# A change to a kernel

A Trainium2 kernel in raw Bass. Each change is traced through the code before it is run; then its result is given, and at the end why.

## The inputs

From the reference program:

~~~python
D_MODEL = 1024
BATCH = 1
SEQ = 1024
DEPTH = 2
A_HEADS = 8
A_HEAD_DIM = 64
A_WIDTH = A_HEADS * A_HEAD_DIM
DILATED_PATTERNS = ((128, 1), (512, 4), (2048, 16))
A_HALF_STEPS = 64
A_BLOCK = 64
REL_BUCKETS = 32
REL_MAX_DISTANCE = 1024
B_HEADS = 4
B_KEY_DIM = 128
B_VAL_DIM = 256
B_K_WIDTH = B_HEADS * B_KEY_DIM
B_V_WIDTH = B_HEADS * B_VAL_DIM
B_GATE_RANK = 16
B_GATE_NORMALIZER = 16.0
C_HEADS = 12
C_HEAD_DIM = 128
C_WIDTH = C_HEADS * C_HEAD_DIM
MIX_WIDTH = A_WIDTH + B_V_WIDTH
AB_IN_WIDTH = 3 * A_WIDTH + 2 * B_K_WIDTH + B_V_WIDTH + 2 * B_GATE_RANK + MIX_WIDTH
C_IN_WIDTH = 5 * C_WIDTH
CHUNK = 32
N_EVEN = (DEPTH + 1) // 2
N_ODD = DEPTH // 2
NORM_EPS = 1e-5
DEEPNORM_ALPHA = (2 * DEPTH) ** 0.25
DEEPNORM_BETA = (8 * DEPTH) ** -0.25
DEPTH_2 = 1
GRID_W = 64
CTX_LEN = 256
CHUNK_2 = 64
CONV_W = 5
POOL_WINDOWS = (2, 4, 8, 16)
POOL_DIM = D_MODEL // 4
POOL_GROUP = POOL_DIM // len(POOL_WINDOWS)
SSD_DIM = 3 * D_MODEL // 8
SSD_HEAD_DIM = 64
EPS = 1e-6
def setup_inputs(seed=0):
    out = dict(first_inputs(seed))
    for name, value in second_inputs(seed + 1).items():
        if name != "x":
            out[name + "_2"] = value
    return out
def setup_inputs(seed=0):
    import zlib
    import numpy as np
    out = dict(_drawn_inputs(seed))
    spreads = {}
    factors = {'gla_gate_up': 2.981,
     'gla_gate_bias': 6.769,
     'gla_norm': 8.0,
     'hgrn_lower_bounds': 8.0,
     'hgrn_norm': 8.0,
     'rel_bias': 8.0,
     'ctx_2': 5.227,
     'c_ctx_2': 7.363,
     'norm1_g_2': 3.071,
     'norm2_g_2': 5.32,
     'pool_scale_2': 6.87,
     'ssd_conv_b_2': 8.0,
     'ssd_d_2': 200.0,
     'ssd_norm_g_2': 5.53,
     'gdn_norm_g_2': 8.0}
    for name, (base, spread) in spreads.items():
        noise = np.random.default_rng([zlib.crc32(name.encode()), seed]).standard_normal(out[name].shape)
        drawn = base * np.exp(spread * noise) if base else spread * noise
        out[name] = __import__('jax').numpy.asarray(drawn.astype(out[name].dtype))
    for name, factor in factors.items():
        out[name] = (out[name] * factor).astype(out[name].dtype)
    return out
~~~

## The kernel

This version passes the check below. Parts that the changes do not touch are left out, as marked.

~~~python
from contextlib import ExitStack
import numpy as np
import concourse.bass as bass
from concourse import mybir
F32 = mybir.dt.float32
I32 = mybir.dt.int32
U32 = mybir.dt.uint32
ALU = mybir.AluOpType
ACT = mybir.ActivationFunctionType
AX_X = mybir.AxisListType.X
P = 128
D = 1024
KB = D // P
SEQ = 1024
BANK = 512
def wait(eng, sem, value):
    if not isinstance(value, int) or value > 0:
        eng.wait_ge(sem, value)
# ... lines 19 to 37 left out
        sb = lambda n, s, d=F32: ctx.enter_context(nc.sbuf_tensor(f"{tag}_{n}", s, d))
        sem = own_semaphores(nc, ctx, tag)
# ... lines 40 to 74 left out
CHANNEL, TOKEN = "channel", "token"
class Job:
    def __init__(self, kind, acts, tokens, weights, col, width, units, dst):
        self.kind, self.acts, self.tokens, self.weights = kind, acts, tokens, weights
        self.col, self.width, self.units, self.dst = col, width, units, dst
        if kind == CHANNEL:
            self.rows = min(width, P)
            self.blocks = width // self.rows
            self.span = min(tokens, BANK)
            self.fills = self.blocks * (tokens // self.span)
            self.staged = self.blocks * tokens
        else:
            self.rows = min(tokens, P)
            tiles = tokens // self.rows
            self.per = min(BANK // width, tiles)
            self.fills = tiles // self.per
            self.staged = tiles * width
def walk(eng, jobs, unit):
    u, f, before = 0, 0, 0
# ... lines 94 to 108 left out
def project(nc, tag, jobs):
    W = max(j.width for j in jobs)
    with ExitStack() as ctx:
        sb = lambda n, s, d=F32: ctx.enter_context(nc.sbuf_tensor(f"{tag}_{n}", s, d))
        sem = own_semaphores(nc, ctx, tag)
# ... lines 114 to 121 left out
        def _(sp):
            def load(job, i, u, f, before, column):
                if u >= 2:
                    sp.wait_ge(filled, 2 * job.fills * i + before)
                src = job.weights.rearrange("(k p) n -> p k n", p=P)[:, :, bass.ds(job.col + column, job.width)]
                sp.dma_start(wbuf[u % 2][:, :, 0:job.width], src).then_inc(w_loaded[u % 2], 16)
# ... lines 128 to 168 left out
        def _(act):
            moves = move(act, 0, lambda o, x: act.activation(o, x, ACT.Copy), act_moved)
            def move_and_store(job, i, u, f, before, column):
# ... lines 172 to 175 left out
                if job.kind == CHANNEL:
                    out = job.dst[bass.ds(column, job.width), :].rearrange("(b p) t -> p b t", p=job.rows)
                    src = stage[u % 2][0:job.rows, 0:job.blocks * job.tokens].rearrange("p (b t) -> p b t", b=job.blocks)
                else:
                    out = job.dst[:, bass.ds(column, job.width)].rearrange("(n p) c -> p n c", p=job.rows)
                    src = stage[u % 2][0:job.rows, 0:job.tokens // job.rows * job.width].rearrange("p (n c) -> p n c", c=job.width)
                act.dma_start(out, src).then_inc(stored[u % 2], 16)
# ... lines 183 to 188 left out
class Background:
    def __init__(self, sb, sem, pbank, jobs, slots, ring, banks, stages, lead=0):
        W = max(j.width for j in jobs)
        self.ring, self.banks, self.stages, self.slots, self.lead = ring, banks, stages, lead + slots, lead
# ... lines 193 to 202 left out
        total = sum(self.count(f) * self.columns(f) for f in range(lead, len(self.fills)))
# ... lines 204 to 233 left out
    def store(self, sp, f):
        u, n = self.fills[f]
        job, c = self.units[u]
        src = self.stage[f % self.stages]
        sp.wait_ge(self.moved, f + 1)
        if job.kind == CHANNEL:
            b, s = n % job.blocks, n // job.blocks * job.span
            at = c * job.width + b * job.rows
            sp.dma_start(job.dst[at:at + job.rows, s:s + job.span], src[0:job.rows, 0:job.span]).then_inc(self.stored[f % self.stages], 16)
        else:
            first, tall = n * job.per * job.rows, job.per * job.rows
            out = job.dst[first:first + tall, c * job.width:(c + 1) * job.width].rearrange("(q p) c -> p q c", p=job.rows)
            sp.dma_start(out, src[0:job.rows, 0:job.per * job.width].rearrange("p (q c) -> p q c", c=job.width)).then_inc(self.stored[f % self.stages], 16)
# ... lines 247 to 282 left out
    def move(self, act, g):
        for f, end in enumerate(self.ended_in):
# ... lines 285 to 289 left out
            act.activation(self.stage[f % self.stages][0:job.rows, 0:m], self.ps[f % self.banks][0:job.rows, 0:m], ACT.Copy).then_inc(self.moved, 1)
# ... lines 291 to 303 left out
def projected_scan(nc, tag, heads, xT, w, bounds, out, gate_out, q_scale):
    PC = P // CH
    POINTS = PC + 1
    PAIRS = POINTS * PC
# ... lines 308 to 341 left out
    for j in range(heads):
        mine = [f for f, (b, _) in enumerate(fills) if blocks[b][5] == j]
# ... lines 344 to 348 left out
    LEAD = 6
    with ExitStack() as ctx:
        sb = lambda n, s, d=F32: ctx.enter_context(nc.sbuf_tensor(f"{tag}_{n}", s, d))
        sem = own_semaphores(nc, ctx, tag)
        pbank = lambda n: ctx.enter_context(nc.psum_tensor(f"{tag}_{n}", [P, BANK], F32))
# ... lines 354 to 386 left out
        ps_a = [pbank("ps_a0"), pbank("ps_a1")]
# ... lines 388 to 405 left out
        def _(sp):
            def load(b):
# ... lines 408 to 410 left out
                src = w.rearrange("(k p) n -> p k n", p=P)[:, :, col:col + width]
                sp.dma_start(ring[:, b % RING, :, 0:width], src).then_inc(w_loaded[b % RING], 16)
# ... lines 413 to 690 left out
        def _(act):
            def move(f):
# ... lines 693 to 703 left out
                elif kind == "v":
                    wait(act, out_done, 2 * TILES * (n - 1))
                    act.activation(v_in[:, n % 2, 2 * part:2 * part + 2, :], bank[:, :].rearrange("p (q c) -> p q c", q=2), ACT.Copy).then_inc(moved, 1)
                else:
                    s = 4 * n + part
                    wait(act, gate_stored[s % GATES], 16 * (s // GATES))
                    act.activation(gstage[:, s % GATES, :, :], bank[:, :].rearrange("p (q c) -> p q c", q=2), ACT.Copy).then_inc(moved, 1)
# ... lines 711 to 724 left out
            def move_keys(h, p):
                act.wait_ge(turned, carried(h, p) + 1)
                wait(act, upd_done, carried(h, max(0, p - 1)))
                act.activation(k_tok[:, p % 2, :, :], ps_a[(TILES * h + p) % 2][:, 0:2 * P].rearrange("p (d c) -> p d c", d=2), ACT.Copy).then_inc(ktok_done, 1)
            def move_out(g):
                act.wait_ge(out_done, g + 1)
                wait(act, stored[g % 2], 32 * (g // 2))
                act.activation(o_stage[:, g % 2, :, :], ps_a[g % 2][:, 2 * P:4 * P].rearrange("p (d c) -> p d c", d=2), ACT.Copy).then_inc(out_moved, 1)
# ... lines 733 to 766 left out
def close_layer(nc, tag, x, x_next, xT_next, o, gate, gain, w_out, ln_gain, ln_bias, V, alpha, attn=None, attn_heads=0):
    WO = o[0].shape[1]
    H = WO // V
    A = attn_heads * 64
# ... lines 771 to 776 left out
    with ExitStack() as ctx:
        sb = lambda n, s, d=F32: ctx.enter_context(nc.sbuf_tensor(f"{tag}_{n}", s, d))
        sem = own_semaphores(nc, ctx, tag)
        pbank = lambda n: ctx.enter_context(nc.psum_tensor(f"{tag}_{n}", [P, BANK], F32))
# ... lines 781 to 809 left out
        summed, squared, gated = sem("summed"), sem("squared"), sem("gated")
# ... lines 811 to 832 left out
        def _(sp):
            def load(i, b):
# ... lines 835 to 838 left out
                if attn is not None:
                    sp.dma_start(parts[:, :, :], attn[:, rows(i, b), :].rearrange("a p n -> p a n")).then_inc(loaded[b], 16)
# ... lines 841 to 844 left out
            for dst, src in ((gains, gain), (lng, ln_gain), (lnb, ln_bias)):
                sp.dma_start(dst[:, :], row_to_all(src, dst.shape[1])).then_inc(vec_loaded, 16)
# ... lines 847 to 860 left out
        def _(pool):
# ... lines 862 to 865 left out
            def front(i, b):
                n = 2 * i + b
                pool.wait_ge(loaded[b], 16 * LOADS * i + 16 * LOADS)
                pool.tensor_tensor(of[:, b, :], of[:, b, :], ob[:, :], ALU.add).then_inc(summed, 1)
# ... lines 870 to 884 left out
        def _(act):
            act.wait_ge(consts, 1)
            def front(i, b):
                n = 2 * i + b
                act.wait_ge(loaded[b], 16 * LOADS * i + 16 * LOADS)
                if attn is not None:
# ... lines 891 to 893 left out
                act.wait_ge(summed, n + 1)
# ... lines 895 to 900 left out
            def move_y(i, b):
                n = 2 * i + b
                for g in range(NB // 4):
                    act.wait_ge(y_turned, 3 * n + g + 1)
                    wait(act, z_made, n)
                    act.activation(yT[:, 4 * g:4 * g + 4, :], ps_y[g][:, :].rearrange("p (j c) -> p j c", j=4), ACT.Copy).then_inc(y_moved, 1)
            def move_x(i, b):
                for h in range(2):
                    act.wait_ge(x_turned, 4 * i + 2 * b + h + 1)
                    act.activation(xT_next[:, 4 * h:4 * h + 4, rows(i, b)],
                                   ps_x[h][:, :].rearrange("p (j c) -> p j c", j=4), ACT.Copy).then_inc(x_moved, 1)
# ... lines 912 to 960 left out
        def _(dve):
            dve.wait_ge(consts, 1)
            def front(i, b):
# ... lines 964 to 967 left out
                if attn is not None:
# ... lines 969 to 1033 left out
AH, AE = 8, 64
# ... lines 1035 to 1037 left out
VEC = 384
VPAD = 256
# ... lines 1040 to 1045 left out
def bucket_constant():
# ... lines 1047 to 1049 left out
    for n, dil in enumerate(DILATIONS):
# ... lines 1051 to 1063 left out
def bias_vectors(nc, tag, rel_bias, buckets, vectors, vpad):
    with ExitStack() as ctx:
        sb = lambda n, s, d=F32: ctx.enter_context(nc.sbuf_tensor(f"{tag}_{n}", s, d))
        sem = own_semaphores(nc, ctx, tag)
# ... lines 1068 to 1074 left out
        def _(sp):
# ... lines 1076 to 1078 left out
            for first in (0, VPAD, VPAD + SEQ, VPAD + SEQ + P):
                if first != VPAD:
                    sp.dma_start(vpad[first:first + P, :], zero[:, :]).then_inc(stored, 16)
            sp.dma_start(vpad[P:2 * P, :], zero[:, :]).then_inc(stored, 16)
            sp.wait_ge(moved, 3)
            sp.dma_start(vectors, vec[:, :]).then_inc(stored, 16)
# ... lines 1085 to 1088 left out
            dve.memset(rb[REL_BUCKETS:REL_BUCKETS + 1, :], 1.0).then_inc(zeroed, 1)
            for n in range(3):
                dve.wait_ge(made, n + 1)
                dve.tensor_scalar(vec[:, n * VEC:(n + 1) * VEC], ps[n][0:AH, 0:VEC], 8.0, None, ALU.mult).then_inc(moved, 1)
        @block.tensor
        def _(pe):
            pe.wait_ge(loaded, 32)
# ... lines 1096 to 1106 stand in the diff
        pbank = lambda n: ctx.enter_context(nc.psum_tensor(f"{tag}_{n}", [P, BANK], F32))
        q = sb("q", [P, 2, SEQ])
        k = sb("k", [P, 2, KP])
        v = sb("v", [P, 2, 9 + 12 + 8, P])
        tab = sb("tab", [P, 2, 2, TAB_W])
        ident = sb("ident", [P, P])
# ... lines 1113 to 1116 left out
        stage = sb("stage", [P, ST, PAIR])
        ps_s = [pbank(f"ps_s{h}") for h in range(2)]
        ps_t, ps_o = pbank("ps_t"), pbank("ps_o")
        LOADS = 2 + 6 + 12
        STORES = (1, 4, 1)
        loaded = [sem("loaded0"), sem("loaded1")]
# ... lines 1123 to 1130 stand in the diff
            return 3 + t % 2 if d == 1 else 5
        def wide(d):
            return P if d == 2 else 2 * P
        def queries(tile, d, t, rows):
            if d == 0:
                return tile[rows, t * P:(t + 1) * P]
# ... lines 1137 to 1150 left out
        def _(sp):
            def load(j):
                b = j % 2
                rows = slice(P * j, P * (j + 1))
                sp.dma_start(q[:, b, :], qT[rows, :]).then_inc(loaded[b], 16)
                sp.dma_start(k[:, b, VPAD:VPAD + SEQ], kT[rows, :]).then_inc(loaded[b], 16)
                sp.dma_start(v[:, b, 0:9, :], vpad[VPAD - STEP:VPAD - STEP + 9 * P, rows].rearrange("(j p) c -> p j c", p=P)).then_inc(loaded[b], 16)
                for r in range(4):
                    sp.dma_start(v[:, b, 9 + 3 * r:12 + 3 * r, :],
                                 vpad[:, rows].rearrange("(j p r) c -> r p j c", p=P, r=4)[r]).then_inc(loaded[b], 16)
                sp.dma_start(v[:, b, 21:29, :], vpad[VPAD:VPAD + SEQ, rows].rearrange("(p t) c -> p t c", t=TILES)).then_inc(loaded[b], 16)
                for h in range(2):
                    head = vectors[2 * j + h:2 * j + h + 1, :]
                    for n, (d, c0, c1) in enumerate(TABLES):
                        at = TAB_AT[n] + TAB_WIDTH[n]
                        src = bass.AP(head.tensor, head.offset + d * VEC + VEC - P + 1 - c1, [[1, P], [1, c1 - c0]])
                        sp.dma_start(tab[:, b, h, at - c1:at - c0], src).then_inc(loaded[b], 16)
            def store(j, d):
                cols = slice(PAIR * j, PAIR * (j + 1))
                sp.wait_ge(o_moved, ST * j + TILES * (d + 1))
                mine = stage[:, TILES * d:TILES * (d + 1), :]
                if d == 0:
                    sp.dma_start(attn[d, :, cols].rearrange("(t p) c -> p t c", p=P), mine).then_inc(stored[d], 16)
                elif d == 1:
                    for r in range(4):
                        sp.dma_start(attn[d, :, cols].rearrange("(h p r) c -> r p h c", p=P, r=4)[r],
# ... lines 1177 to 1182 stand in the diff
                    store(j, s // TILES)
                if s == ST - 1 and j + 2 < HEADS:
                    sp.wait_ge(o_made, ST * (j + 1))
                    load(j + 2)
            bg.begin(sp)
# ... lines 1188 to 1202 stand in the diff
        def _(pool):
            make_identity(pool, ident)
            for b in range(2):
# ... lines 1206 to 1211 stand in the diff
        def _(pe):
            def score(g):
                j, s = g // ST, g % ST
                b, d, t = j % 2, s // TILES, s % TILES
                if s == 0:
                    pe.wait_ge(loaded[b], 16 * LOADS * (j // 2 + 1))
# ... lines 1218 to 1223 left out
            def turn(g):
                s = g % ST
# ... lines 1226 to 1232 left out
            def values(g):
                j, s = g // ST, g % ST
                b, d, t = j % 2, s // TILES, s % TILES
                pe.wait_ge(p_moved, g + 1)
                wait(pe, o_moved, g)
                n = wide(d) // P
                for h in range(2):
                    for c in range(n):
# ... lines 1241 to 1246 stand in the diff
            score(0)
            score(1)
            for g in range(HEADS * ST):
                turn(g)
                if g + 2 < HEADS * ST:
# ... lines 1252 to 1257 stand in the diff
        def _(dve):
            def bias(g):
                j, s = g // ST, g % ST
                b, d, t = j % 2, s // TILES, s % TILES
                if s % TILES == 0:
                    wait(dve, stored[d], 16 * STORES[d] * j)
                dve.wait_ge(scored, g + 1)
                wait(dve, p_done, g - 1)
                at = TAB_AT[table_of(d, t)]
                for h in range(2):
                    dve.tensor_tensor_reduce(s_sb[:, s % 2, h, 0:wide(d)], ps_s[h][:, 0:wide(d)],
                                             tab[:, b, h, at:at + wide(d)][:, ::-1], 1.0, -3e38, ALU.add, ALU.max,
# ... lines 1270 to 1275 stand in the diff
            dve.wait_ge(consts, 1)
            for g in range(HEADS * ST):
                if g % ST == 0:
                    dve.wait_ge(loaded[g // ST % 2], 16 * LOADS * (g // ST // 2 + 1))
# ... lines 1280 to 1285 stand in the diff
        def _(act):
            def exps(g):
                s = g % ST
                d = s // TILES
                act.wait_ge(biased, g + 1)
                wait(act, p_turned, g - 1)
                for h in range(2):
                    last = act.activation(p_sb[:, s % 2, h, 0:wide(d)], s_sb[:, s % 2, h, 0:wide(d)], ACT.Exp,
                                          bias=shift[:, s % 2, h:h + 1], scale=0.125, accum_out=stage[:, s, P + 2 + h:P + 3 + h])
                last.then_inc(p_done, 1)
            def move(g):
                s = g % ST
                n = wide(s // TILES) // P
# ... lines 1299 to 1307 stand in the diff
                bg.move(act, LEAD + g)
            move(HEADS * ST - 1)
            bg.move(act, LEAD + HEADS * ST)
EPS2 = 1e-6
CTX = 256
ROWS2 = SEQ + CTX
GRID_W = 64
GRID_H = SEQ // GRID_W
RANK = 16
def low_rank_scan(nc, tag, heads, V, qT, kT, vals, lowT, up, gate_bias, out, g_scale, q_scale, jobs):
    PC = P // CH
    POINTS = PC + 1
    PAIRS = POINTS * PC
# ... lines 1321 to 1323 left out
    LEAD = 4
    C = heads * P
    with ExitStack() as ctx:
        sb = lambda n, s, d=F32: ctx.enter_context(nc.sbuf_tensor(f"{tag}_{n}", s, d))
        sem = own_semaphores(nc, ctx, tag)
        pbank = lambda n: ctx.enter_context(nc.psum_tensor(f"{tag}_{n}", [P, BANK], F32))
# ... lines 1330 to 1352 left out
        bg = Background(sb, sem, pbank, jobs, 3 * STEPS, 3, 3, 3, lead=LEAD)
# ... lines 1354 to 1359 left out
        def _(sp):
            def load_keys(h):
                rows = slice(P * h, P * (h + 1))
                wait(sp, q_done, 2 * h)
                sp.dma_start(q_in[:, :], qT[rows, :]).then_inc(q_loaded, 16)
                wait(sp, k_done, 2 * h)
                sp.dma_start(k_in[:, :], kT[rows, :]).then_inc(k_loaded, 16)
# ... lines 1367 to 1613 left out
        def _(act):
# ... lines 1615 to 1635 left out
            def move_keys(h, p):
                act.wait_ge(turned, carried(h, p) + 1)
                wait(act, upd_done, carried(h, max(0, p - 1)))
                act.activation(k_tok[:, p % 2, :, :], ps_k[:, 0:2 * P].rearrange("p (d c) -> p d c", d=2), ACT.Copy).then_inc(ktok_done, 1)
            def move_out(g):
                act.wait_ge(out_done, g + 1)
                wait(act, stored[g % 2], 32 * (g // 2))
                act.activation(o_stage[:, g % 2, :, :], ps_o[:, 0:2 * V].rearrange("p (d c) -> p d c", d=2), ACT.Copy).then_inc(out_moved, 1)
# ... lines 1644 to 1683 left out
def modulate(nc, tag, x, tokens, gain, ada, ada_bias, row, shift_at, scale_at, hT, hT_cols=None, h=None):
    T = tokens // P
    DEPTH = 4
    with ExitStack() as ctx:
        sb = lambda n, s, d=F32: ctx.enter_context(nc.sbuf_tensor(f"{tag}_{n}", s, d))
        sem = own_semaphores(nc, ctx, tag)
# ... lines 1690 to 1704 left out
        def _(sp):
# ... lines 1706 to 1711 left out
            for n, src in enumerate((gain, ada[row, scale_at:scale_at + D], ada_bias[scale_at:scale_at + D],
                                     ada[row, shift_at:shift_at + D], ada_bias[shift_at:shift_at + D])):
                sp.dma_start(vecs[:, n, :], row_to_all(src, D)).then_inc(vec_loaded, 16)
# ... lines 1715 to 1760 left out
        def _(act):
# ... lines 1762 to 1770 left out
            for t in range(T):
                if t + 1 < T:
                    norm(t + 1)
                for g in range(2):
                    act.wait_ge(turned, 2 * t + g + 1)
                    act.activation(hT[:, 4 * g:4 * g + 4, t * P:(t + 1) * P],
                                   ps[(2 * t + g) % 4][:, :].rearrange("p (j c) -> p j c", j=4), ACT.Copy).then_inc(moved, 1)
# ... lines 1778 to 1790 left out
EDGE = 8
def pool_branch(nc, tag, uT, pool_w, pool_scale, yT):
    G = 64
    WIDE = SEQ + 2 * EDGE
    with ExitStack() as ctx:
        sb = lambda n, s, d=F32: ctx.enter_context(nc.sbuf_tensor(f"{tag}_{n}", s, d))
        sem = own_semaphores(nc, ctx, tag)
        u = sb("u", [P, 2, WIDE])
        sums = [sb(f"s{n}", [P, 2, WIDE]) for n in POOL_WINDOWS]
        ones = sb("ones", [P, 4 * EDGE])
# ... lines 1801 to 1891 left out
CONV_W = CTX_AT + CTX + HALO
def conv_silu(nc, tag, uT, w, bias, tok, chan=None, chan_from=0, jobs=None):
    C = uT.shape[0]
    NT = C // P
    LEAD = 2 if jobs else 0
    with ExitStack() as ctx:
        sb = lambda n, s, d=F32: ctx.enter_context(nc.sbuf_tensor(f"{tag}_{n}", s, d))
        sem = own_semaphores(nc, ctx, tag)
        u = sb("u", [P, 2, CONV_W])
        taps, shift = sb("taps", [P, TAPS, NT]), sb("shift", [P, NT])
        acc, out, stage = sb("acc", [P, 2, CONV_W]), sb("out", [P, 2, CONV_W]), sb("stage", [P, 2, T2, P])
        ident = sb("ident", [P, P])
        pbank = lambda n: ctx.enter_context(nc.psum_tensor(f"{tag}_{n}", [P, BANK], F32))
# ... lines 1905 to 1910 left out
        bg = Background(sb, sem, pbank, jobs, NT, 3, 3, 3, lead=LEAD) if jobs else None
# ... lines 1912 to 1970 left out
        def _(act):
# ... lines 1972 to 1982 left out
            for n in range(NT):
# ... lines 1984 to 1988 left out
                for g, (a, b) in enumerate(GROUPS):
                    act.wait_ge(turned, 3 * n + g + 1)
                    act.activation(stage[:, n % 2, a:b, :], ps[(3 * n + g) % 4][:, 0:(b - a) * P].rearrange("p (t c) -> p t c", c=P),
                                   ACT.Copy).then_inc(moved, 1)
# ... lines 1993 to 2024 left out
def token_decays(nc, tag, dt_raw, dt_bias, a_log, ab, gdn_bias, gdn_a_log, dt, beta, cum, from_start, to_end, whole, logs):
    N = 4 * SH
    with ExitStack() as ctx:
        sb = lambda n, s, d=F32: ctx.enter_context(nc.sbuf_tensor(f"{tag}_{n}", s, d))
        sem = own_semaphores(nc, ctx, tag)
# ... lines 2030 to 2033 left out
        tri, ones = sb("tri", [P, 2, P]), sb("ones", [P, P])
# ... lines 2035 to 2039 left out
        def _(sp):
# ... lines 2041 to 2045 left out
            for dst, src in ((shift[:, 0:2 * SH], dt_bias), (shift[:, 2 * SH:N], gdn_bias), (rate[:, 0:2 * SH], a_log), (rate[:, 2 * SH:N], gdn_a_log)):
                sp.dma_start(dst, row_to_all(flat(src), 2 * SH)).then_inc(loaded, 16)
        @block.gpsimd
        def _(pool):
            decay_masks(pool, tri)
            pool.memset(ones[:, :], 1.0).then_inc(consts, 1)
# ... lines 2052 to 2102 left out
def ssd_scan(nc, tag, tok, chan, z, d_skip, norm_g, dt, cum, from_start, to_end, whole, logs, y_out):
    BC = 2 * N_STATE
    HG = SH // 2 * SE
    with ExitStack() as ctx:
        sb = lambda n, s, d=F32: ctx.enter_context(nc.sbuf_tensor(f"{tag}_{n}", s, d))
        sem = own_semaphores(nc, ctx, tag)
        pbank = lambda n: ctx.enter_context(nc.psum_tensor(f"{tag}_{n}", [P, BANK], F32))
# ... lines 2110 to 2291 left out
PAIRS = GH // 2
# ... lines 2293 to 2296 left out
SUB = 32
QUARTERS = P // SUB
ROWS_B = HALF * GH
def unit_of(t, d):
    return next(2 * s + d for s in range(STEPS) if order(s, d) == t)
def gdn_prepare(nc, tag, tok, beta, cum, logs, k_n, qT, kT, H, beta_rows, diag, attn_out, jobs):
    LEAD = 3
    with ExitStack() as ctx:
        sb = lambda n, s, d=F32: ctx.enter_context(nc.sbuf_tensor(f"{tag}_{n}", s, d))
        sem = own_semaphores(nc, ctx, tag)
        pbank = lambda n: ctx.enter_context(nc.psum_tensor(f"{tag}_{n}", [P, BANK], F32))
# ... lines 2308 to 2324 left out
        bg = Background(sb, sem, pbank, jobs, 3 * T2, 3, 2, 3, lead=LEAD)
# ... lines 2326 to 2474 left out
        def _(act):
            act.wait_ge(beta_turned, 1)
            act.activation(beta_T[0:2 * T2 * GH, :], ps_t[0][0:2 * T2 * GH, 0:P], ACT.Copy).then_inc(beta_moved, 1)
# ... lines 2478 to 2482 left out
            for k, t in enumerate(TILE_ORDER):
                bg.move(act, LEAD + 3 * k)
                for m, dst in enumerate((qT, kT)):
                    act.wait_ge(turned, 2 * k + m + 1)
                    act.activation(dst[:, :, t * P:(t + 1) * P], ps_t[m][:, 0:PAIRS * P].rearrange("p (g i) -> p g i", g=PAIRS),
                                   ACT.Copy).then_inc(t_moved, 1)
# ... lines 2489 to 2491 left out
                for m in range(2):
                    out = kk[:, k % 2, :, :].rearrange("p (g m) i -> p m g i", m=2)[:, m]
                    act.activation(out, ps_t[m][:, 0:PAIRS * P].rearrange("p (g i) -> p g i", g=PAIRS), ACT.Copy).then_inc(kk_moved, 1)
# ... lines 2495 to 2498 left out
def gdn_base(nc, tag, beta_rows, diag, lower_rows, upper_rows, jobs):
    PARTS = sum(j.units * j.fills for j in jobs)
    with ExitStack() as ctx:
        sb = lambda n, s, d=F32: ctx.enter_context(nc.sbuf_tensor(f"{tag}_{n}", s, d))
        sem = own_semaphores(nc, ctx, tag)
        pbank = lambda n: ctx.enter_context(nc.psum_tensor(f"{tag}_{n}", [P, BANK], F32))
# ... lines 2505 to 2511 left out
        bg = Background(sb, sem, pbank, jobs, 1, 3, 4, 3, lead=PARTS)
# ... lines 2513 to 2516 left out
        def _(sp):
            sp.wait_ge(cleared, 1)
            for b in range(2):
                for q in range(QUARTERS):
                    src = beta_rows[2 * ROWS_B * b:2 * ROWS_B * (b + 1), SUB * q:SUB * (q + 1)].rearrange("(x d) i -> x d i", d=2)
                    sp.dma_start(rows[valid(q), b, :, :], src).then_inc(rows_loaded, 16)
# ... lines 2523 to 2577 left out
        def _(act):
            for g in range(bg.slots + 1):
                bg.move(act, g)
            for b in range(2):
# ... lines 2582 to 2584 left out
                act.activation(S_T[:, :, :, :], S[:, b, :, :, :].rearrange("p d j i -> p d i j"), ACT.Copy).then_inc(base_turned, 1)
def gdn_levels(nc, tag, beta, H, lower_rows, upper_rows, inv_out):
    with ExitStack() as ctx:
        sb = lambda n, s, d=F32: ctx.enter_context(nc.sbuf_tensor(f"{tag}_{n}", s, d))
        sem = own_semaphores(nc, ctx, tag)
        pbank = lambda n: ctx.enter_context(nc.psum_tensor(f"{tag}_{n}", [P, BANK], F32))
# ... lines 2591 to 2596 left out
        ps_a, ps_e = [pbank("ps_a0"), pbank("ps_a1")], [pbank("ps_e0"), pbank("ps_e1")]
# ... lines 2598 to 2727 left out
        def _(act):
# ... lines 2729 to 2738 left out
            for k in range(T2):
                for g in range(2):
# ... lines 2741 to 2744 left out
                    act.activation(F_T[:, k % 2, three(g), :], bank(ps_f[g]), ACT.Copy).then_inc(f_moved, 1)
# ... lines 2746 to 2748 left out
        def _(dve):
            dve.wait_ge(consts, 1)
            def moving(k):
                t = TILE_ORDER[k]
                for g in range(2):
                    dve.wait_ge(x32_made, 2 * k + 1 + g)
                    wait(dve, p_made, k - 1)
                    for q in range(QUARTERS):
                        part, at = quarter(q), SUB * (1 - q % 2)
                        src = bank(ps_a[g])[part, :, quarter(q ^ 1)]
# ... lines 2759 to 2791 left out
def gdn_scan(nc, tag, inv, attn, tok, k_n, qT, kT, beta, from_start, to_end, whole, gate_ab, norm_g, y_out):
    with ExitStack() as ctx:
        sb = lambda n, s, d=F32: ctx.enter_context(nc.sbuf_tensor(f"{tag}_{n}", s, d))
        sem = own_semaphores(nc, ctx, tag)
        pbank = lambda n: ctx.enter_context(nc.psum_tensor(f"{tag}_{n}", [P, BANK], F32))
# ... lines 2797 to 2824 left out
        def _(sp):
# ... lines 2826 to 2828 left out
            for s in range(STEPS):
                for d in DIRS:
                    wait(sp, new_made[d], s - 1)
                    sp.dma_start(inv_t[d][:, s % 2, :], inv[2 * s + d]).then_inc(inv_loaded[d][s % 2], 16)
                    if s >= FIRST:
                        wait(sp, o_made[d], s - 1 - FIRST)
                        sp.dma_start(att_t[d][:, s % 2, :], attn[2 * s + d]).then_inc(att_loaded[d][s % 2], 16)
# ... lines 2836 to 3002 left out
        def _(act):
# ... lines 3004 to 3011 left out
            for s in range(STEPS):
                for d in DIRS:
# ... lines 3014 to 3016 left out
                    act.activation(new[d][:, :], ps_n[d][:, 0:GW], ACT.Copy).then_inc(new_moved[d], 1)
# ... lines 3018 to 3024 left out
def mix_and_route(nc, tag, x, x_next, h, pool_yT, y_ssd, y_gdn, w_out, ada, ada_bias, norm_g, router_w, idx, gates, start_weights):
# ... lines 3026 to 3029 left out
    with ExitStack() as ctx:
        sb = lambda n, s, d=F32: ctx.enter_context(nc.sbuf_tensor(f"{tag}_{n}", s, d))
        sem = own_semaphores(nc, ctx, tag)
        pbank = lambda n: ctx.enter_context(nc.psum_tensor(f"{tag}_{n}", [P, BANK], F32))
# ... lines 3034 to 3046 left out
        top, total = sb("top", [P, TILES]), sb("total", [P, TILES])
# ... lines 3048 to 3060 left out
        def _(sp):
            def load(t):
                rows = slice(t * P, (t + 1) * P)
                wait(sp, summed, t - 1)
                wait(sp, turned, 2 * (t - 1))
                for src, dst in ((y_ssd, y[:, t % 2, 0, :]), (y_gdn, y[:, t % 2, 1, :]), (x, xt[:, t % 2, :])):
                    sp.dma_start(dst, src[rows, :]).then_inc(loaded[t % 2], 16)
# ... lines 3068 to 3070 left out
            for dst, src in ((gate[:, :], ada[0, GATE:GATE + D]), (out[:, 0, :], ada_bias[GATE:GATE + D]),
                             (scaled[:, :], ada[0, SCALE:SCALE + D]), (part[:, 0, :], ada_bias[SCALE:SCALE + D]), (gain[:, :], norm_g),
                             (shift[:, :], ada[0, SHIFT:SHIFT + D]), (part[:, 1, :], ada_bias[SHIFT:SHIFT + D])):
                sp.dma_start(dst, row_to_all(src, D)).then_inc(vecs_loaded, 16)
            sp.dma_start(rw[:, :, :], router_w.rearrange("(k p) e -> p k e", p=P)).then_inc(rw_loaded, 16)
            def store(t):
                rows = slice(t * P, (t + 1) * P)
                sp.wait_ge(summed, t + 1)
# ... lines 3079 to 3092 left out
        def _(pool):
# ... lines 3094 to 3102 left out
            for t in range(TILES):
                pool.wait_ge(gated, t + 1)
                pool.tensor_tensor(part[:, t % 2, :], part[:, t % 2, :], xt[:, t % 2, :], ALU.add).then_inc(summed, 1)
# ... lines 3106 to 3159 left out
        def _(act):
            act.wait_ge(consts, 1)
            def move_y(t):
                for g in range(2):
                    act.wait_ge(turned, 2 * t + g + 1)
                    wait(act, made, t - 1)
                    act.activation(yT[:, t % 2, 3 * g:3 * g + 3, :], ps_t[g][:, 0:3 * P].rearrange("p (j c) -> p j c", j=3),
                                   ACT.Copy).then_inc(t_moved, 1)
            def norm(t):
                b = t % 2
                act.wait_ge(summed, t + 1)
# ... lines 3171 to 3173 left out
            def move_h(t):
                for g in range(2):
                    act.wait_ge(h_turned, 2 * t + g + 1)
                    wait(act, l_made, t - 1)
                    act.activation(hT[:, t % 2, 4 * g:4 * g + 4, :], ps_h[g][:, :].rearrange("p (j c) -> p j c", j=4), ACT.Copy).then_inc(h_moved, 1)
# ... lines 3179 to 3189 left out
        def _(dve):
# ... lines 3191 to 3225 left out
            dve.reciprocal(top[:, :], total[:, :])
# ... lines 3227 to 3249 left out
def expert_buffers(nc, ctx, tag):
    sb = lambda n, s: ctx.enter_context(nc.sbuf_tensor(f"{tag}_{n}", s, F32))
    sem = own_semaphores(nc, ctx, tag)
    wg, wu, wd = sb("wg", [P, 2, KB, FF]), sb("wu", [P, 2, KB, FF]), sb("wd", [P, 2, FF // P, D])
    return (wg, wu, wd, [sem("gu_loaded0"), sem("gu_loaded1")], [sem("d_loaded0"), sem("d_loaded1")])
def experts_and_norm(nc, tag, h, idx, gates, weights, w_gate, w_up, w_down, total, ada, ada_bias, gate_at, gain, out):
    FB = FF // P
    with ExitStack() as ctx:
        sb = lambda n, s, d=F32: ctx.enter_context(nc.sbuf_tensor(f"{tag}_{n}", s, d))
        sem = own_semaphores(nc, ctx, tag)
        pbank = lambda n: ctx.enter_context(nc.psum_tensor(f"{tag}_{n}", [P, BANK], F32))
# ... lines 3261 to 3270 left out
        xT = sb("xT", [P, 2, KB, P])
# ... lines 3272 to 3287 left out
        def _(sp):
            for n, src in enumerate((ada[0, gate_at:gate_at + D], ada_bias[gate_at:gate_at + D], gain)):
                sp.dma_start(vecs[:, n, :], row_to_all(src, D)).then_inc(vecs_loaded, 16)
# ... lines 3291 to 3295 left out
            for t in range(TILES):
                sp.dma_start(tt[:, t, :], total[t * P:(t + 1) * P, :]).then_inc(t_loaded[t], 16)
# ... lines 3298 to 3303 left out
        def _(pool):
# ... lines 3305 to 3314 left out
            def scatter(n, b):
# ... lines 3316 to 3320 left out
                pool.indirect_dma_start(out=total, out_offset=bass.IndirectOffsetOnAxis(ap=idx_out[b][:, 0:1], axis=0),
# ... lines 3322 to 3376 left out
        def _(act):
            def move_x(n, b):
                for g in range(2):
                    act.wait_ge(turned, 2 * n + g + 1)
                    act.activation(xT[:, b, 4 * g:4 * g + 4, :], ps_t[g][:, :].rearrange("p (j c) -> p j c", j=4), ACT.Copy).then_inc(t_moved, 1)
            def one(i, b, more):
# ... lines 3383 to 3390 left out
                act.activation(hidT[:, :, :], ps_h[:, :].rearrange("p (j c) -> p j c", j=FB), ACT.Copy).then_inc(h_moved, 1)
# ... lines 3392 to 3404 left out
        def _(pe):
# ... lines 3406 to 3414 left out
            def one(i, b, more):
# ... lines 3416 to 3419 left out
                for k in range(KB):
                    last = pe.matmul(ps_g[:, :], xT[:, b, k, :], wg[:, b, k, :], start=(k == 0), stop=(k == KB - 1))
                last.then_inc(g_made, 1)
                pe.wait_ge(hid_done, n)
                for k in range(KB):
                    last = pe.matmul(ps_u[:, :], xT[:, b, k, :], wu[:, b, k, :], start=(k == 0), stop=(k == KB - 1))
# ... lines 3426 to 3451 left out
def network(nc, x, w_in_ab, gla_gate_up, gla_gate_bias, gla_norm, w_out_ab, w_in_c, hgrn_bounds, hgrn_norm, w_out_c,
            rel_bias, ln_gain, ln_bias, c_2, ctx_2, c_ctx_2, norm1_g_2, norm2_g_2, ada_w_2, ada_b_2, w_in_2, w_out_2,
# ... lines 3454 to 3456 left out
    dram = lambda name, *shape: nc.dram_tensor(name, list(shape), F32).ap()
    A, B, C = 512, 1024, 1536
    x1, x2, x3, h = (dram(n, SEQ, D) for n in ("x1", "x2", "x3", "h"))
    ada = dram("ada", 2, 6 * D)
    alpha = 2 ** 0.5
    scale = P ** -0.5
    with nc.sbuf_tensor("xT", [P, KB, SEQ], F32) as xT:
        transpose_in(nc, "tin", x[0], xT, SEQ)
        vpad, vectors, attn = dram("vpad", SEQ + 2 * VPAD, A), dram("vectors", AH, 3 * VEC), dram("attn", 3, SEQ, A + 16)
        qa, ka, qb, kb = (dram(n, A, SEQ) for n in ("qa", "ka", "qb", "kb"))
        vb, low, gate_l0 = dram("vb", SEQ, B), dram("low", 2 * RANK, SEQ), dram("gate_l0", SEQ, A + B)
        gla_o = [dram(f"gla_o{d}", SEQ, B) for d in range(2)]
        bias_vectors(nc, "bv", rel_bias, buckets, vectors, vpad)
        with nc.sbuf_tensor("sT", [P, KB, 2], F32) as sT:
            condition(nc, "cond", c_2, c_ctx_2, sT)
            w = w_in_ab[0]
            project(nc, "in0", [
                Job(CHANNEL, xT, SEQ, w, 0, 256, 2, qa),
                Job(CHANNEL, xT, SEQ, w, A, 256, 2, ka),
                Job(TOKEN, xT, SEQ, w, 2 * A, 256, 2, vpad[VPAD:VPAD + SEQ, :]),
            ])
            dilated_attention(nc, "att", qa, ka, vpad, vectors, attn, [
                Job(CHANNEL, xT, SEQ, w, 5 * A + B, 2 * RANK, 1, low),
# ... lines 3480 to 3489 stand in the diff
        gate_l1 = dram("gate_l1", SEQ, C)
        hgrn_o = [dram(f"hgrn_o{d}", SEQ, C) for d in range(2)]
        projected_scan(nc, "hgrn", C // P, xT, w_in_c[0], hgrn_bounds, hgrn_o, gate_l1, scale)
        close_layer(nc, "end1", x1, x2, xT, hgrn_o, gate_l1, hgrn_norm[0], w_out_c[0], ln_gain[1], ln_bias[1], P, alpha)
    poolT, pooledT = dram("poolT", 2 * P, SEQ), dram("pooledT", 2 * P, SEQ)
    z, dt_raw = dram("z", SEQ, Z_WIDTH), dram("dt_raw", ROWS2, DT_WIDTH)
# ... lines 3496 to 3510 left out
    with ExitStack() as outer:
# ... lines 3512 to 3515 left out
        with ExitStack() as ctx:
            sb = lambda n, s: ctx.enter_context(nc.sbuf_tensor(n, s, F32))
            k_n = sb("gdn_k_n", [P, T2, GW])
            qT, kT = (sb(n, [P, PAIRS, ROWS2]) for n in ("gdn_qT", "gdn_kT"))
            with nc.sbuf_tensor("hT", [P, KB, SEQ], F32) as hT:
                with nc.sbuf_tensor("hT_cols", [P, KB, SEQ], F32) as hT_cols, nc.sbuf_tensor("hcT", [P, KB, CTX], F32) as hcT:
                    modulate(nc, "mod1", x2, SEQ, norm1_g_2[0], ada, ada_b_2[0], 0, 0, D, hT, hT_cols)
                    modulate(nc, "modc", ctx_2[0], CTX, norm1_g_2[0], ada, ada_b_2[0], 1, 0, D, hcT)
                    project(nc, "in2", [
                        Job(TOKEN, hT, SEQ, w, dt_at, DT_WIDTH, 1, dt_raw[lat, :]),
                        Job(CHANNEL, hT_cols, SEQ, w, qkv_at, 256, 4, qkvT[:, lat]),
                        Job(CHANNEL, hT_cols, SEQ, w, qkv_at + 1024, 128, 1, qkvT[1024:QKV_WIDTH, lat]),
                        Job(TOKEN, hT_cols, SEQ, w, gate_at + first, GATE_AB - first, 1, gate_ab[lat, first:GATE_AB]),
                        Job(TOKEN, hcT, CTX, w, dt_at, DT_WIDTH, 1, dt_raw[con, :]),
                        Job(CHANNEL, hcT, CTX, w, qkv_at, 256, 4, qkvT[:, con]),
                        Job(CHANNEL, hcT, CTX, w, qkv_at + 1024, 128, 1, qkvT[1024:QKV_WIDTH, con]),
                        Job(TOKEN, hcT, CTX, w, ab_at, 2 * DT_WIDTH, 1, gate_ab[con, Z_WIDTH:GATE_AB]),
                    ])
                    conv_silu(nc, "cgdn", qkvT, gdn_conv_w_2[0], None, qkv, jobs=[
                        Job(TOKEN, hT_cols, SEQ, w, gate_at, first, 1, gate_ab[lat, 0:first]),
                        Job(CHANNEL, hcT, CTX, w, xbc_at, 128, 7, xbcT[:, con]),
# ... lines 3537 to 3539 left out
                with nc.sbuf_tensor("gdn_H", [P, T2, GH, P], F32) as H:
                    gdn_prepare(nc, "gdnp", qkv, beta, cum, logs, k_n, qT, kT, H, beta_rows, diag, attn_out, [
                        Job(CHANNEL, hT, SEQ, w, xbc_at, 128, 7, xbcT[:, lat]),
                    ])
                    gdn_base(nc, "gdnb", beta_rows, diag, lower_rows, upper_rows, [
                        Job(CHANNEL, hT, SEQ, w, 0, 128, 2, poolT),
                        Job(TOKEN, hT, SEQ, w, 2 * P, 192, 2, z),
# ... lines 3547 to 3549 left out
            gdn_scan(nc, "gdns", inv_out, attn_out, qkv, k_n, qT, kT, beta, from_start, to_end, whole, gate_ab, gdn_norm_g_2[0], y_gdn)
        ssd_scan(nc, "ssd", xbc, bcT, z, ssd_d_2[0], ssd_norm_g_2[0], dt, *decays, y_ssd)
    pool_branch(nc, "pool", poolT, pool_w_2[0], pool_scale_2[0], pooledT)
    with ExitStack() as ctx:
# ... lines 3554 to 3557 left out
        mix_and_route(nc, "mix", x2, x3, h, pooledT, y_ssd, y_gdn, w_out_2[0], ada, ada_b_2[0], norm2_g_2[0], router_w_2[0],
                      idx, gates, lambda sp, e: load_expert(sp, weights, wg, wu, wd, e, e))
        experts_and_norm(nc, "exp", h, idx, gates, weights, wg, wu, wd, x3, ada, ada_b_2[0], 5 * D, final_norm_g_2, out[0])
_INS = ['x', 'w_in_ab', 'gla_gate_up', 'gla_gate_bias', 'gla_norm', 'w_out_ab', 'w_in_c', 'hgrn_lower_bounds',
        'hgrn_norm', 'w_out_c', 'rel_bias', 'ln_gain', 'ln_bias', 'c_2', 'ctx_2', 'c_ctx_2', 'norm1_g_2', 'norm2_g_2',
        'ada_w_2', 'ada_b_2', 'w_in_2', 'w_out_2', 'pool_w_2', 'pool_scale_2', 'ssd_conv_w_2', 'ssd_conv_b_2',
# ... lines 3564 to 3584 left out
~~~

## The check

Each version is built for the chip and then run in the instruction-level simulator with its race detector on. The run must end, and the outputs must be finite and agree with the reference within bounds. A version can fail by a data race, a semaphore race, a deadlock, NaN or inf, wrong values, a read of memory that it has not written, or a refusal by the build. The simulator fills memory that was never written with NaN and refuses most reads of bytes that still belong to an earlier tile.

## Change 1, to the kernel above

~~~diff
--- before.py
+++ after.py
@@ -1096,11 +1096,14 @@
             pe.wait_ge(zeroed, 2)
             for n in range(3):
                 pe.matmul(ps[n][0:AH, 0:VEC], rb[:, :], bk[:, n * VEC:(n + 1) * VEC], start=True, stop=True).then_inc(made, 1)
-def dilated_attention(nc, tag, qT, kT, vpad, vectors, attn, jobs):
+def dilated_attention(nc, tag, qT, kT, vpad, vectors, attn, jobs, sT, ada_w, ada):
     ST = 3 * TILES
     KP = VPAD + SEQ + VPAD
     HEADS = AH // 2
     LEAD = 6
+    ADA_W = 256
+    ADA_UNITS = 6 * D // ADA_W
+    BOTH_ROWS = 2 * D // ADA_W
     with ExitStack() as ctx:
         sb = lambda n, s, d=F32: ctx.enter_context(nc.sbuf_tensor(f"{tag}_{n}", s, d))
         sem = own_semaphores(nc, ctx, tag)
@@ -1123,8 +1126,22 @@
         names = ("consts", "scored", "biased", "p_done", "p_turned", "p_moved", "o_made", "o_moved")
         consts, scored, biased, p_done, p_turned, p_moved, o_made, o_moved = (sem(n) for n in names)
         stored = [sem(f"stored{n}") for n in range(3)]
-        bg = Background(sb, sem, pbank, jobs, HEADS * ST, 3, 4, 3, lead=LEAD)
+        w_ada = sb("w_ada", [P, 3, KB, ADA_W])
+        acc, ones, row = sb("acc", [P, 2, 2, ADA_W]), sb("ones", [P, 1]), sb("row", [1, 2, 2, ADA_W])
+        ps_a = pbank("ps_a")
+        ada_loaded, ada_stored = [sem(f"ada_loaded{b}") for b in range(3)], [sem("ada_stored0"), sem("ada_stored1")]
+        weighted, summed, row_moved = (sem(n) for n in ("weighted", "summed", "row_moved"))
+        bg = Background(sb, sem, pbank, jobs, HEADS * ST, 3, 3, 3, lead=LEAD)
         block = ctx.enter_context(nc.Block())
+        def rows_of(u):
+            return 2 if u < BOTH_ROWS else 1
+        def due(u):
+            return unit_ends[u] // 3 + 2
+        PRODUCTS = [(u, kb, r) for u in range(ADA_UNITS) for kb in range(KB) for r in range(rows_of(u))]
+        unit_ends = [n for n, (u, kb, r) in enumerate(PRODUCTS) if kb == KB - 1 and r == rows_of(u) - 1]
+        def products_in(g):
+            return range(3 * g, min(3 * g + 3, len(PRODUCTS)))
+        unit_due = {due(u): u for u in range(ADA_UNITS)}
         def table_of(d, t):
             if d == 0:
                 return 1 if t == 0 else 2 if t == TILES - 1 else 0
@@ -1177,6 +1194,14 @@
                                      mine[:, 2 * r:2 * r + 2, :]).then_inc(stored[d], 16)
                 else:
                     sp.dma_start(attn[d, :, cols].rearrange("(p t) c -> p t c", t=TILES), mine).then_inc(stored[d], 16)
+            def load_ada(u):
+                wait(sp, weighted, u - 2)
+                src = ada_w[:, u * ADA_W:(u + 1) * ADA_W].rearrange("(k p) n -> p k n", p=P)
+                sp.dma_start(w_ada[:, u % 3, :, :], src).then_inc(ada_loaded[u % 3], 16)
+            def store_ada(u):
+                sp.wait_ge(row_moved, u + 1)
+                n = rows_of(u)
+                sp.dma_start(ada[0:n, u * ADA_W:(u + 1) * ADA_W].rearrange("(a r) c -> a r c", a=1), row[:, u % 2, 0:n, :]).then_inc(ada_stored[u % 2], 16)
             def late(g):
                 j, s = g // ST, g % ST
                 if s % TILES == TILES - 1:
@@ -1188,15 +1213,24 @@
             sp.wait_ge(consts, 1)
             load(0)
             load(1)
+            load_ada(0)
+            load_ada(1)
+            load_ada(2)
             for g in range(LEAD):
                 bg.transfer(sp, g)
             for g in range(HEADS * ST):
                 bg.transfer(sp, LEAD + g)
+                if g + 1 in unit_due and unit_due[g + 1] + 3 < ADA_UNITS:
+                    load_ada(unit_due[g + 1] + 3)
+                if g - 2 in unit_due:
+                    store_ada(unit_due[g - 2])
                 if g > 2:
                     late(g - 3)
             for g in range(HEADS * ST - 3, HEADS * ST):
                 late(g)
             bg.end(sp)
+            for b in range(2):
+                sp.wait_ge(ada_stored[b], 8 * ADA_UNITS)
             for d in range(3):
                 sp.wait_ge(stored[d], 16 * STORES[d] * HEADS)
         @block.gpsimd
@@ -1206,6 +1240,8 @@
                 pool.memset(k[:, b, 0:VPAD], 0.0)
                 pool.memset(k[:, b, VPAD + SEQ:KP], 0.0)
                 pool.memset(tab[:, b, :, :], 8 * NEG)
+            pool.drain()
+            pool.memset(ones[:, :], 1.0)
             pool.drain()
             pool.memset(ident[0:1, 0:1], 1.0).then_inc(consts, 1)
         @block.tensor
@@ -1241,6 +1277,11 @@
                         last = pe.matmul(ps_o[:, h * AE:(h + 1) * AE], pT[:, s % 2, h, c, :], v[:, b, v_block(d, t) + c, h * AE:(h + 1) * AE],
                                          start=(c == 0), stop=(c == n - 1))
                 last.then_inc(o_made, 1)
+            def total(u):
+                n = rows_of(u)
+                pe.wait_ge(weighted, u + 1)
+                wait(pe, row_moved, u)
+                pe.matmul(ps_a[0:1, 0:n * ADA_W], ones[:, :], acc[:, u % 2, 0:n, :], start=True, stop=True).then_inc(summed, 1)
             pe.wait_ge(consts, 1)
             for g in range(LEAD):
                 bg.multiply(pe, g)
@@ -1252,6 +1293,8 @@
                     score(g + 2)
                 if g:
                     values(g - 1)
+                if g in unit_due:
+                    total(unit_due[g])
                 bg.multiply(pe, LEAD + g)
             values(HEADS * ST - 1)
         @block.vector
@@ -1270,6 +1313,17 @@
                                              stage[:, s, P + h:P + h + 1])
                 dve.drain()
                 dve.tensor_scalar(shift[:, s % 2, :], stage[:, s, P:P + 2], -0.125, None, ALU.mult).then_inc(biased, 1)
+            def weigh(u, kb, r):
+                if kb == 0 and r == 0:
+                    dve.wait_ge(ada_loaded[u % 3], 16 * (u // 3 + 1))
+                    wait(dve, summed, u - 1)
+                mine, w, s = acc[:, u % 2, r, :], w_ada[:, u % 3, kb, :], sT[:, kb, r:r + 1]
+                if kb == 0:
+                    last = dve.tensor_scalar(mine, w, s, None, ALU.mult)
+                else:
+                    last = dve.scalar_tensor_tensor(out=mine, in0=w, scalar=s, in1=mine, op0=ALU.mult, op1=ALU.add)
+                if kb == KB - 1 and r == rows_of(u) - 1:
+                    last.then_inc(weighted, 1)
             def move_out(g):
                 dve.wait_ge(o_made, g + 1)
                 dve.tensor_copy(stage[:, g % ST, 0:P], ps_o[:, 0:P]).then_inc(o_moved, 1)
@@ -1280,6 +1334,10 @@
                 bias(g)
                 if g > 1:
                     move_out(g - 2)
+                for n in products_in(g):
+                    if PRODUCTS[n][2] == 0:
+                        dve.drain()
+                    weigh(*PRODUCTS[n])
             move_out(HEADS * ST - 2)
             move_out(HEADS * ST - 1)
         @block.scalar
@@ -1299,9 +1357,16 @@
                 act.wait_ge(p_turned, g + 1)
                 wait(act, o_made, g - 1)
                 act.activation(pT[:, s % 2, :, 0:n, :], ps_t[:, :].rearrange("p (h c q) -> p h c q", h=2, q=P)[:, :, 0:n, :], ACT.Copy).then_inc(p_moved, 1)
+            def move_row(u):
+                n = rows_of(u)
+                act.wait_ge(summed, u + 1)
+                wait(act, ada_stored[u % 2], 16 * (u // 2))
+                act.activation(row[:, u % 2, 0:n, :], ps_a[0:1, 0:n * ADA_W].rearrange("p (r c) -> p r c", c=ADA_W), ACT.Copy).then_inc(row_moved, 1)
             for g in range(LEAD):
                 bg.move(act, g)
             for g in range(HEADS * ST):
+                if g - 1 in unit_due:
+                    move_row(unit_due[g - 1])
                 exps(g)
                 if g:
                     move(g - 1)
@@ -3480,10 +3545,9 @@
                 Job(CHANNEL, xT, SEQ, w, 3 * A, 256, 2, qb),
                 Job(CHANNEL, xT, SEQ, w, 4 * A, 256, 2, kb),
                 Job(TOKEN, xT, SEQ, w, 5 * A, 256, 4, vb),
-            ])
+            ], sT, ada_w_2[0], ada)
             low_rank_scan(nc, "gla", 4, B // 4, qb, kb, vb, low, gla_gate_up[0], gla_gate_bias[0], gla_o, 1 / 16, scale, [
                 Job(TOKEN, xT, SEQ, w, 5 * A + B + 2 * RANK, 256, 6, gate_l0),
-                Job(TOKEN, sT, 2, ada_w_2[0], 0, 256, 24, ada),
             ])
         close_layer(nc, "end0", x[0], x1, xT, gla_o, gate_l0, gla_norm[0], w_out_ab[0], ln_gain[0], ln_bias[0],
                     B // 4, alpha, attn=attn, attn_heads=AH)
~~~

### Trace

1. The diff in order.
 - New arguments `sT, ada_w, ada`; constants `ADA_W`, `ADA_UNITS`, `BOTH_ROWS`.
 - New SBUF `w_ada`, `acc`, `ones`, `row`; new bank `ps_a`; eight semaphores; `Background` banks 4 to 3; schedule tables.
 - SP: `load_ada`, `store_ada`, three early loads, calls in the loop, final waits on `ada_stored`.
 - Pool: a drain and the memset of `ones`.
 - PE: `total(u)`. DVE: `weigh`, up to three products per g. ACT: `move_row`.
 - `network`: the ada Job leaves `low_rank_scan` and its operands go to attention.

2. Schedule numbers. `ADA_UNITS` = 6144/256 = 24 and `BOTH_ROWS` = 8. Products are 8·8·2 + 16·8 = 256, placed at g = 0..85. Ends are 15, 31, ..., 127, then 135, ..., 255. `due` gives 7 for u=0, 44 for u=7, 47 for u=8, 87 for u=23. Spacing is at least 2, so no keys collide. The loop has 4·24 = 96 trips. For u=23 the total is at 87, the row move at 88 and the store at 89, so every unit is emitted.

3. Are all weights loaded? Units 0..2 load before the loop. `unit_due[g + 1] + 3 < ADA_UNITS` gives 3..23, once each. `load_ada(u)` waits `weighted >= u-2`, meaning unit u-3, the previous user of slot `u % 3`, is finished. For u=3 that is weighted 1. DVE's threshold for u=3 is 32 on slot 0, matching the second load. Loads of one slot never overlap, because the second follows `weighted`, which follows DVE's wait on the first.

4. Does DVE get stale accumulators? `acc` is read and written by consecutive products. The Trainium skill's Vector page says back-to-back operations do not protect a same-engine read-after-write. For two rows the order is (kb0,r0), (kb0,r1), drain, (kb1,r0), (kb1,r1): each row's previous write lies before a drain. For one row every product has r == 0 and a drain. A unit starts with kb == 0, r == 0 and overwrites via `tensor_scalar`, so unwritten acc bytes are never read.

5. Who frees `acc[:, u % 2]`? Before unit u, DVE waits `summed >= u-1`, so totals 0..u-2 are complete. PE waits `weighted >= u+1`, attached to the last product; the queue is FIFO and the earlier row's product precedes it.

6. Could DVE and PE wait in a circle? Unit u≥10 starts at G = start//3 and needs total(u-2), due at (start-9)//3 + 2 = G-1. u=9: start 136, G=45, total(7) at 44. PE trip G-1 runs `turn(G-1)`, `score(G+1)`, `values(G-2)`, `total`. The body of `score` is left out, but `ps_s[h]` is not indexed by parity, so at the strictest it needs bias(G). DVE runs bias(G) before `weigh` in trip G. `values(G-2)` needs `o_moved >= G-2`, and DVE ran move_out(G-2) in that trip. So there is no cycle, though the margin is only one trip.

7. PE and ACT. `total(u)` waits `row_moved >= u`, from `move_row(u-1)` at ACT trip due(u-1)+1, at most due(u)-1, placed before `exps`. `move_row` at trip g needs PE trip g-1, whose turn needs exps(g-1) and whose values need move(g-2); both are already issued on ACT. `ps_a` alternates between PE write and ACT read under `summed` and `row_moved`, so the bank does not collide.

8. SP. `load_ada` at g = end//3+1 waits on DVE trip g-1. That trip may need PE trip g-2, whose transfers were issued by then. Weights for u arrive well ahead: u=11 starts at 152//3 = 50, while its load is issued at due(8)-1 = 46. `late(g-3)` already waited on move_out(g-3), also DVE trip g-1. `store_ada` at due+2 waits on ACT trip due+1. No circle appears here.

9. Row buffers. ACT waits `ada_stored[u % 2] >= 16*(u//2)`; for u=2 that is 16, store 0 complete. For u=23 it is 176, eleven stores. Each store on a semaphore follows ACT's wait on the previous one, so partial increments do not mix. The final `8 * ADA_UNITS` = 192 = 16·12 covers all twelve stores per slot before the block ends.

10. Space. PSUM is ps_s 2, ps_t, ps_o, ps_a and bg 3: eight banks. New SBUF is 24576 + 4096 + 4 + 4096 bytes, 32 KiB. Printed holders are xT 32K, q 8K, k 12K, v 29K, stage about 12.4K (PAIR 132 from 528/4), and a bg ring 24K and stage 6K if sized by the printed loads; small score tiles take about 12K. `tab` has six tables of at most 256 columns, at most 24K. The estimate is about 192K against about 208K, not within 5 KiB.

11. Can bg live with three banks? It has 2+8+8+16 = 34 fills, six in the lead. The remaining 28 spread over 96 slots, so a bank reused three fills later has long been movable. In the lead, fill 3 needs fill 0, moved by ACT in its own lead loop. Some other callers use `3, 3, 3` and `3, 2, 3`.

12. Operands. `ones[:, :]` is [128,1], and `acc[:, u % 2, 0:n, :]` streams n·256 ≤ 512 columns to partition 0 of one bank. The moving AP is 3-D while the output is 2-D; element counts agree and acc is contiguous. No stated rule forbids it. Activation output and input are [1,n,256]; the DMA sides are [1,n,256] as well. `scalar_tensor_tensor` takes a [P,1] fp32 pointer and two SBUF inputs starting at partition 0, so the quadrant hazard cannot arise. `ones` is followed by a drain before the `consts` increment.

13. Values. `(k p) n` pairs input row kb·128+p with `sT[:, kb, r]`, the layout the removed Job used. `ada[1, 2048:]` stays unwritten. Printed readers of row 1 are `modc` with columns 0 and D, width D each, ending at 2048. Mix and experts read row 0. sT is alive through the call, after `condition`.

14. `low_rank_scan` keeps 24 gate fills with lead 4, leaving 20 to spread; width stays 256. No wait elsewhere names the removed Job.

15. Forecast: nothing fails in the traced code. The riskiest new access is DVE reusing `acc[:, u % 2]` while PE sums it; `wait(dve, summed, u - 1)` closes it without a cycle, since that total lies in PE trip G-1. Remaining doubt is the matmul's mixed AP ranks and unseen Background lines.

Verdict before the run: it passes the check (chance of passing: 87 in 100).

### Result

The version passed the check. It also gave the right result on a Trainium2 chip.

## Why change 1 passed

A near version failed with a data race:

~~~text
RaceCondition: Single-core race (core 0)
READ(att_acc) without proper synchronization with prior op WRITE(att_acc) which is DVE instruction #426, but this READ is only synchronized with DVE instructions through #425.
Prior Instruction I-3435 : DVE TensorScalarPtr out=[dt.float32@att_acc_set:[[1024, 128], [1, 256]]] in=[dt.float32@att_w_ada_set+512:[[4096, 128], [1, 256]], dt.float32@sT_set+4:[[16, 128], [1, 1]], dt.float32@att_acc_set:[[1024, 128], [1, 256]]] op0=AluOpType.mult reverse0=False op1=AluOpType.add reverse1=False apply_transpose=False is_tensor_scalar_addr=False is_scalar_tensor_tensor=True is_tensor_tensor_scan=False negate_second_output=False 
[cut]
~~~

From that version to this one (the hunks that bear on the fault; 4 others are left out):

~~~diff
--- before.py
+++ after.py
@@ -1336,5 +1336,5 @@
                     move_out(g - 2)
                 for n in products_in(g):
-                    if n % 2 == 0:
+                    if PRODUCTS[n][2] == 0:
                         dve.drain()
                     weigh(*PRODUCTS[n])
~~~

The place most easily broken is the read-after-write on `acc`: each product after its row's first reads `mine`, which an earlier DVE instruction wrote. `if PRODUCTS[n][2] == 0:` drains before every product with r == 0. With two rows, a row's previous write lies ahead of that drain. With one row, every product has r == 0, so each is drained.

The near version drained on `n % 2 == 0`. That equals r == 0 only while units have two rows, up to n = 127. Its message prints a write to `att_acc_set` at offset 0, from `att_w_ada_set+512` (kb 2 of slot 0) and `sT_set+4` (kb 2, row 0). The message names no reading instruction; the likely pair is unit 8, n = 130 writing and n = 131 reading. Products 129 to 131 share trip 43, and 131 is odd, so no drain parts 130 and 131. The earlier pair, 128 and 129, straddles trips 42 and 43, where the `dve.drain()` inside `bias` parts them.

The Trainium skill's Vector engine page decides: back-to-back DVE instructions do not make a same-engine read-after-write safe. The message shows that the checker enforces it. The other hunks deepen the weight buffer, and the message does not concern them. The new version passed both the simulator and the chip.

The trace in hindsight. Step 4 decided it, with both product orders traced to a drain. Step 8 is false where it says "`late(g-3)` already waited on move_out(g-3)": in trip g `load_ada` is issued before `late(g - 3)`, and `late` stores only when `s % TILES == TILES - 1`. Its no-circle conclusion stands: DVE trip g-1 needs at most PE trip g-2. The `score` wait in step 6, the table and small-tile sizes in step 10 and the bank reuse in step 11 rested on left-out lines. The result settles the open doubts about the matmul's mixed AP ranks, space and the three-bank `Background`.

To carry over. When a DVE accumulation is interleaved by rows and its row count changes midway, check that every read of the accumulator has a drain or wait after its previous write; a parity test on the running product index holds only while the rows come in pairs.
